# A change to a kernel

A Trainium2 kernel in raw Bass. Each change is traced through the code before it is run; then its result is given, and at the end why.

## The inputs

From the reference program:

~~~python
D_MODEL = 1024
BATCH = 1
SEQ = 512
DEPTH = 2
CTX_LEN = 256
GRID_W = 64
N_MIXERS = 3
EPS = 1e-6
ROPE_THETA = 10000.0
GLA_HEADS = 4
GLA_DK = D_MODEL // 2 // GLA_HEADS
GLA_DV = D_MODEL // GLA_HEADS
GLA_GATE_RANK = 16
GLA_TAU = 16.0
GLA_CHUNK = 64
DIFF_HD = 64
DIFF_HEADS = D_MODEL // (2 * DIFF_HD)
DIFF_QBLOCK = 128
SSD_DINNER = 2 * D_MODEL
SSD_HEADDIM = 64
SSD_HEADS = SSD_DINNER // SSD_HEADDIM
SSD_STATE = 128
SSD_GROUPS = 4
SSD_CONV = 5
SSD_CHUNK = 128
PEER_KEYS = 128
PEER_EXPERTS = PEER_KEYS * PEER_KEYS
PEER_HEADS = 8
PEER_DKEY = 256
PEER_TOPK = 16
PEER_CHUNK = 128
kernel_name = "hybrid_gla_diffattn_ssd_peer_dit"
~~~

The reference program's inputs, by name, type and shape:

~~~text
x: float32 [1, 512, 1024]
c: float32 [1, 1024]
ctx: float32 [1, 256, 1024]
c_ctx: float32 [1024]
norm1_g: float32 [2, 1024]
norm2_g: float32 [2, 1024]
w_mod: float32 [2, 1024, 6144]
b_mod: float32 [2, 6144]
peer_wq: float32 [2, 1024, 2048]
peer_subkeys: float32 [2, 2, 128, 128]
peer_u: float32 [2, 16384, 1024]
peer_v: float32 [2, 16384, 1024]
gla_w_in: float32 [1, 1024, 3104]
gla_w_alpha: float32 [1, 2, 16, 512]
gla_b_alpha: float32 [1, 2, 512]
gla_norm_g: float32 [1, 256]
gla_w_out: float32 [1, 1024, 1024]
diff_w_in: float32 [1, 1024, 3072]
diff_lambda: float32 [1, 4, 64]
diff_norm_g: float32 [1, 128]
diff_w_out: float32 [1, 1024, 1024]
ssd_w_in: float32 [0, 1024, 5184]
ssd_conv_w: float32 [0, 5, 3072]
ssd_conv_b: float32 [0, 3072]
ssd_dt_bias: float32 [0, 2, 32]
ssd_a_log: float32 [0, 2, 32]
ssd_d: float32 [0, 32]
ssd_norm_g: float32 [0, 2048]
ssd_w_out: float32 [0, 2048, 1024]
final_g: float32 [1024]
~~~

## The kernel

This version passes the check below. Parts that the changes do not touch are left out, as marked.

~~~python
import itertools
import math
from contextlib import ExitStack
import numpy as np
import concourse.bass as bass
from concourse import mybir
from concourse.alu_op_type import AluOpType as ALU
F32 = mybir.dt.float32
F32R = mybir.dt.float32r
U32 = mybir.dt.uint32
ACT = mybir.ActivationFunctionType
AX = mybir.AxisListType
ds = bass.ds
P = 128
D = 1024
C = D // P
NCTX = 256
NLAT = 512
T = NCTX + NLAT
CTX, LAT = (0, NCTX, 0), (NCTX, NLAT, 1)
DEPTH = 2
EPS = 1e-6
# ... lines 23 to 26 left out
LEVELS = 7
# ... lines 28 to 31 left out
BACKWARD = list(range(CTX_CHUNKS))[::-1] + list(range(CTX_CHUNKS, CHUNKS))[::-1]
NMASK = 2 * LEVELS + 1
HD = 64
DIFF_HEADS = D // (2 * HD)
GRID_W = 64
LAMBDA_INIT = 0.8 - 0.6 * math.exp(-0.3 * 1)
HEADS = 8
KEYS = 128
TOPK = 16
PAIRS = HEADS * TOPK
CAND = 10 * 8
SEARCHED = (0, 0)
U_SLOTS, V_SLOTS = 4, 8
SPARSE_TILES = (3, 2)
GROUP = 2
QUAD = 4
TURN_UNITS = 2 * KEYS // QUAD
# ... lines 49 to 84 left out
def rope_tables():
    n = HD // 4
    freqs = np.float32(10000.0) ** (-np.arange(n, dtype=np.float32) / np.float32(n))
    rows = NLAT // GRID_W
# ... lines 89 to 101 left out
class Chain:
    def __init__(self, sem):
        self.sem, self.base, self.n, self.turn = sem, 0, 0, None
    def loop(self, turn, per):
        self.turn, self.per = turn, per
    def inc(self, ins):
        ins.then_inc(self.sem, 1)
        self.n += 1
    def wait(self, engine):
        at = self.base + self.n
        engine.wait_ge(self.sem, at if self.turn is None else self.turn * self.per + at)
    def done(self, engine, ins):
        self.inc(ins)
        self.wait(engine)
# ... lines 116 to 119 left out
def build(nc, a, out):
    ctx = ExitStack()
    with ctx:
        def sem(name):
            return ctx.enter_context(nc.semaphore(name))
        def sb(name, width, dt=F32):
            return ctx.enter_context(nc.sbuf_tensor(name, [P, width], dt))
        B = Names()
        B.a, B.out = a, out
        held, kept, B.used = {}, {}, []
        def stage_sem(name):
            if name not in held:
                held[name] = sem(name)
            B.used.append(held[name])
            return held[name]
        def kept_sem(name):
            if name not in kept:
                kept[name] = sem(name)
            return kept[name]
        B.sem, B.kept = stage_sem, kept_sem
        B.u_in, B.v_in = ([sem(f"peer_{x}_row_in{s}") for s in range(n)] for x, n in (("u", U_SLOTS), ("v", V_SLOTS)))
        B.rows_before = 0
        B.u_rows = [nc.dram_tensor(f"u_rows{layer}", (KEYS * KEYS, D), F32, kind="Internal").ap() for layer in range(DEPTH)]
        B.ps = ctx.enter_context(nc.psum_tensor("ps", [P, 8, 512], F32))
        B.h = sb("hidden", C * T)[:, :].rearrange("p (c t) -> p c t", c=C)
        with nc.sbuf_tensor("mixer_in_parts", [P, C * T], F32R) as whole:
            B.x_r = whole[:, :].rearrange("p (c t) -> p c t", c=C)
        B.x = sb("mixer_in", C * T)[:, :].rearrange("p (c t) -> p c t", c=C)
        B.mod = sb("modulation", DEPTH * 6 * C * 2)[:, :].rearrange("p (l k c s) -> p l k c s", l=DEPTH, k=6, s=2)
        small = sb("small", 4 * C + C + 5 * 2)
        B.gains = small[:, 0:5 * C].rearrange("p (n c) -> p n c", n=5)
        B.mod_bias = sb("mod_bias", DEPTH * 6 * C)[:, :]
        B.cond = sb("cond", 2 * C)[:, :].rearrange("p (c s) -> p c s", s=2)
        B.ident = sb("identity", P)
        B.ones = sb("ones", P)
        with nc.sbuf_tensor("mixer_arena", [P, MIXER_ARENA], F32) as whole:
            B.mixer_arena = whole
        with nc.sbuf_tensor("expert_rows", [P, (U_SLOTS + V_SLOTS) * D], F32) as whole:
            rows = whole[:, :].rearrange("p (s d) -> p s d", d=D)
            B.u_ring, B.v_ring = rows[:, 0:U_SLOTS, :], rows[:, U_SLOTS:, :]
        B.xr = sb("ffn_in_parts", 2 * C * T, F32R)[:, :].rearrange("p (s c t) -> p s c t", s=2, c=C)
        with nc.sbuf_tensor("spare_arena", [P, PART_ARENA], F32) as whole:
            B.spare_arena = whole
        B.part_arena = sb("part_arena", PART_ARENA, F32R)
        B.best = sb("best", BEST)
        with nc.sbuf_tensor("peer_part_arena", [P, PEER_ARENA], F32R) as whole:
            B.peer_arena_r = whole
        B.peer_arena = sb("peer_arena", PEER_ARENA)
        B.g_dram = nc.dram_tensor("gates", (T // TG, P, KEYS * TG), F32, kind="Internal").ap()
        def make(stage, *args):
            B.used = []
            made = stage(B, *args)
            made["used"] = B.used
            return made
        B.start_loads = [(B.h, a["hidden"]), (small[:, 0:5 * C], a["gains"])]
        stages = [make(modulation)]
        for layer, segs in ((0, (CTX, LAT)), (1, (LAT,))):
            project = make(project_out, a["gla_w_out"] if layer == 0 else a["diff_w_out"], segs[0][0], layer, segs)
            mixer = make(gla if layer == 0 else attention, project["ahead"])
            keys = make(product_keys, layer, segs)
            stages += [make(norm, layer, B.gains[:, layer], 0, 1, (CTX, LAT), 0, mixer["ahead"]),
                       mixer, project,
                       make(norm, layer, B.gains[:, 2 + layer], 3, 4, segs, SPARSE_TILES[layer], keys["ahead"]),
                       keys, make(peer, layer, segs)]
        stages += [make(norm, 1, B.gains[:, 4], None, None, (LAT,))]
        seen = set()
        for stage in stages:
            stage["again"] = [s for s in stage["used"] if s.name in seen]
            seen |= {s.name for s in stage["used"]}
        out_written = sem("out_written")
        stage_done, cleared = sem("stage_done"), sem("cleared")
        def run(engine, which):
            def meet():
                engine.drain().then_inc(stage_done, 1)
                meetings.append(1)
                engine.wait_ge(stage_done, 5 * len(meetings))
            meetings, clears = [], []
            for stage in stages:
                if which == "sync":
                    for s in stage["again"]:
                        engine.sem_clear(s).then_inc(cleared, 1)
                clears.extend(stage["again"])
                if stage["again"]:
                    engine.wait_ge(cleared, len(clears))
                    engine.drain()
                if which in stage:
                    stage[which](engine)
# ... lines 207 to 217 left out
        def _(dve):
            dve.memset(B.ones[:, :], 1.0)
# ... lines 220 to 226 left out
class Arena:
    def __init__(self, ap):
        self.ap, self.at = ap, 0
    def take(self, width, dt=None):
        v = self.ap[:, self.at:self.at + width]
        self.at += width
        return v if dt is None else v.bitcast(dt)
class ModTiles:
    def __init__(self, B, arenas, name, first, per, at):
        self.B, self.first, self.per = B, first, per
        self.w = [ar.take(per * C * P).rearrange("p (m c n) -> p m c n", m=per, c=C) for ar in arenas]
        self.out = at.rearrange("p (m s) -> p m s", s=2)
        self.w_in = [B.sem(f"{name}_w_in{s}") for s in range(2)]
        self.used, self.summed, self.added = (B.sem(f"{name}_{x}") for x in ("w_used", "summed", "added"))
    def load(self, sp, n, slot):
        sp.wait_ge(self.used, n + 1)
# ... lines 243 to 245 left out
    def multiply(self, pe, n, slot, at):
# ... lines 247 to 251 left out
        mm.then_inc(self.used, 1)
    def add(self, dve, n, tiles):
        at = ds(self.first + n * tiles, tiles)
        dve.tensor_tensor(self.B.mod.rearrange("p l k c s -> p (l k c) s")[:, at, :], self.out[:, 0:tiles, :],
                          self.B.mod_bias[:, at].unsqueeze(2).to_broadcast([P, tiles, 2]), ALU.add).then_inc(self.added, 1)
class RowTurner:
    def __init__(self, B, first, count, inside, outside):
        self.first, self.count, self.inside, self.outside = first, count, inside, outside
        self.src = [B.a["peer_u"][layer] for layer in range(DEPTH)]
        self.dst = [x.rearrange("(j b p) (s e) -> j s p b e", j=KEYS // QUAD, b=4, s=2) for x in B.u_rows]
        self.loaded = [B.sem(f"turn_loaded{s}") for s in range(len(inside))]
        self.stored = [B.sem(f"turn_stored{s}") for s in range(len(outside))]
        self.turned = B.sem("turn_turned")
    def load(self, queue, n):
        s = n % len(self.inside)
        layer, at = divmod(self.first + n, TURN_UNITS)
        quad, half = divmod(at, 2)
        for r in (0, 2, 1, 3):
            queue.dma_start(self.inside[s][32 * r:32 * r + 32, :].rearrange("p (a n) -> p a n", a=4),
                            self.src[layer][QUAD * quad + r, :, 4 * half:4 * half + 4, :].rearrange("(a p) c i -> p a (c i)", a=4)
# ... lines 272 to 286 left out
    def follow(self, queue, n):
        layer, at = divmod(self.first + n, TURN_UNITS)
        quad, half = divmod(at, 2)
        for x in range(2):
            t = (2 * n + x) % len(self.outside)
            queue.wait_ge(self.turned, 4 * n + 2 * x + 2)
            queue.dma_start(self.dst[layer][quad, half][:, 2 * x:2 * x + 2, :], self.outside[t].rearrange("p (b e) -> p b e", b=2)
# ... lines 294 to 300 left out
def modulation(B):
    QUADS = 2 * C // 4
    ar = Arena(B.mixer_arena)
# ... lines 304 to 306 left out
    out = B.ps[:, QUADS, 0:4 * C].rearrange("p (m s) -> p m s", s=2)
    cond_in, cond_ready, start_in, summed, moved, turned = (
        B.sem(x) for x in ("cond_in", "cond_ready", "start_in", "summed", "moved", "turn_turned"))
    w_in = [B.sem(f"tile_in{n}") for n in range(QUADS)]
    def sync(sp):
        sp.dma_start(raw, B.a["cond"]).then_inc(cond_in, 16)
        sp.dma_start(B.mod_bias, B.a["b_mod"]).then_inc(cond_in, 16)
        for n in range(QUADS):
            at = slice(4 * n, 4 * n + 4)
            sp.dma_start(w[:, at].rearrange("p m c n -> p m (c n)"), B.a["w_mod"][at].rearrange("m p c n -> p m (c n)")
                         ).then_inc(w_in[n], 16)
            if n == 0:
                sp.dma_start(B.ident[:, :], B.a["ident"]).then_inc(cond_in, 16)
        for to, at in B.start_loads:
            sp.dma_start(to, at).then_inc(start_in, 16)
        sp.wait_ge(start_in, 16 * len(B.start_loads))
    def tensor(pe):
        def turn(n):
            pe.wait_ge(moved, n + 1)
            for m in range(4 * n, 4 * n + 4):
                mm = pe.transpose(out[:, m, :], across[:, m * P:m * P + P], B.ident[0:2, 0:2])
            mm.then_inc(turned, 1)
        pe.wait_ge(cond_ready, 1)
        pe.wait_ge(cond_in, 48)
        for n in range(QUADS):
            pe.wait_ge(w_in[n], 16)
            for c in range(C):
                mm = pe.matmul(B.ps[0:2, n, :], B.cond[:, c, :], w[:, 4 * n:4 * n + 4, c, :], start=c == 0, stop=c == C - 1)
            mm.then_inc(summed, 1)
            if n:
                turn(n - 1)
        turn(QUADS - 1)
    def scalar(act):
        act.wait_ge(cond_in, 48)
        act.activation(B.cond, raw, ACT.Silu).then_inc(cond_ready, 1)
        for n in range(QUADS):
            act.wait_ge(summed, n + 1)
            act.copy(across[:, 4 * n * P:(4 * n + 4) * P], B.ps[0:2, n, :]).then_inc(moved, 1)
    def vector(dve):
        dve.wait_ge(cond_in, 48)
        dve.wait_ge(turned, QUADS)
        dve.tensor_tensor(B.mod.rearrange("p l k c s -> p (l k c) s")[:, 0:2 * C, :], out,
                          B.mod_bias[:, 0:2 * C].unsqueeze(2).to_broadcast([P, 2 * C, 2]), ALU.add)
    return {"sync": sync, "tensor": tensor, "scalar": scalar, "vector": vector}
def norm(B, layer, gain, shift, scale, segs, split=0, ahead=None):
    dst = B.x
    ar = Arena(B.peer_arena if split else B.mixer_arena)
# ... lines 354 to 394 stand in the diff
                mm.then_inc(row_mm, 1)
    def vector(dve):
        chain = Chain(chain_s)
        if shift is not None:
            chain.inc(dve.scalar_tensor_tensor(out=factor, in0=B.mod[:, layer, scale], scalar=1.0,
                                               in1=gain.unsqueeze(2).to_broadcast([P, C, 2]),
# ... lines 401 to 433 stand in the diff
    return {"sync": sync, "scalar": scalar, "tensor": tensor, "vector": vector}
def gla(B, project_ahead):
    H, DV2 = GLA_HEADS, GLA_DV // P
    ar = Arena(B.mixer_arena)
    oT = ar.take(C * T).rearrange("p (c t) -> p c t", c=C)
    wqkg = ar.take(C * 512).rearrange("p (c n) -> p c n", c=C)
    wv = ar.take(C * GLA_DV).rearrange("p (c n) -> p c n", c=C)
    wlo = ar.take(C * 2 * GLA_RANK).rearrange("p (c n) -> p c n", c=C)
    lo = ar.take(T)
    walpha = ar.take(2 * 512).rearrange("p (d n) -> p d n", d=2)
    sums = [ar.take((LEVELS + 2) * P) for _ in range(2)]
    masks = ar.take(NMASK * P)
    q, k = ([ar.take(T) for _ in range(2)] for _ in range(2))
    v = [ar.take(CHUNKS * GLA_DV).rearrange("p (n v) -> p n v", n=CHUNKS) for _ in range(2)]
    la = [ar.take(2 * CHUNKS * P) for _ in range(2)]
    dec = ar.take((2 * LEVELS + 2) * P)
    dec_f, dec_b = dec[:, 0:(LEVELS + 2) * P], dec[:, (LEVELS + 2) * P:]
    masked, pT = ar.take(NMASK * P), ar.take(P)
    dec_e = [ar.take(2 * P) for _ in range(2)]
    q_f, k_d, k_t = ar.take(P), ar.take(P), ar.take(P)
    q_b = ar.take(T)
    s_f = [ar.take(GLA_DV) for _ in range(2)]
    s_b = ar.take(CHUNKS * GLA_DV).rearrange("p (n v) -> p n v", n=CHUNKS)
    o = ar.take(DV2 * T).rearrange("p (v t) -> p v t", v=DV2)
    sq = masked[:, 0:DV2 * T].rearrange("p (v t) -> p v t", v=DV2)
    ms, r, tmp = dec[:, 0:T], dec[:, T:2 * T], masked[:, 0:T]
    ngain = ar.take(DV2)
    LOW = 2 * GLA_RANK + 1
    ps = B.ps
    MOD = 4 * C // H
    BESIDE = [range(MOD * s // CHUNKS, MOD * (s + 1) // CHUNKS) for s in range(CHUNKS)]
    mod = ModTiles(B, (ar, ar), "mod", 2 * C, 1, ps[:, 7, 0:2 * MOD])
    names = ("const_in", "w_in", "wv_in", "lo_mm", "lo_ev", "u_mm", "u_ev", "z_chain", "z_act", "la_ok", "passed",
             "eb_mm", "eb_ok", "kd_ok", "kt_mm", "kt_ok", "st_mm", "st_ok",
             "ex_mm", "ex_ok", "rf_ok", "rb_ok", "sc_mm", "sc_read", "pt_ok", "fkt_mm", "fkt_ok", "fst_mm", "fst_ok",
             "o_mm", "o_ev", "sq_ok", "ms_mm", "ms_ok", "root_ok", "silu_ok", "head_ok", "dve_chain")
    (const_in, w_in, wv_in, lo_mm, lo_ev, u_mm, u_ev, z_chain, z_act, la_ok, passed,
     eb_mm, eb_ok, kd_ok, kt_mm, kt_ok, st_mm, st_ok,
     ex_mm, ex_ok, rf_ok, rb_ok, sc_mm, sc_read, pt_ok, fkt_mm, fkt_ok, fst_mm, fst_ok,
     o_mm, o_ev, sq_ok, ms_mm, ms_ok, root_ok, silu_ok, head_ok, dve_chain) = (
        B.kept("gla_" + x) if x in ("const_in", "w_in", "wv_in") else B.sem(x) for x in names)
    NB = len(BACKWARD) - 1
    scale = P ** -0.5
    Q, K, G0, G1, V, Z = range(6)
    UNITS = [(K, CTX), (Z, (1, 0)), (Q, CTX), (Z, (1, 1)), (G0, CTX), (Z, (0, 0)), (G1, CTX), (Z, (0, 1)),
             (K, LAT), (Q, LAT), (G0, LAT), (G1, LAT), (V, 0), (V, 1), (V, 2)]
# ... lines 480 to 482 left out
    LAST_QKG = max(u for u, (what, _) in enumerate(UNITS) if what < V)
    QK_DONE = 1 + max(n for n, (what, _) in enumerate(x for x in UNITS if x[0] != Z) if what in (Q, K))
# ... lines 485 to 496 left out
    turner = RowTurner(B, 0, BEFORE + UNITS_OF_HEAD * H, [rows_in[:, s * 2 * D:s * 2 * D + 2 * D] for s in range(2)],
                       [rows_in[:, 4 * D + s * D:5 * D + s * D] for s in range(2)])
    hidden_in = B.sem("hidden_in")
    def heads(engine, head):
        for h in range(H):
            head(h, h % 2, h == 0, h == H - 1)
    def block(ap, level, half):
        return ap.rearrange("p (n two w) -> p n two w", two=2, w=1 << level)[:, :, half, :]
# ... lines 505 to 508 left out
    def ahead(sp):
# ... lines 510 to 514 left out
        sp.dma_start(sums[0], B.a["range_sums"][0]).then_inc(const_in, 16)
        sp.dma_start(sums[1], B.a["range_sums"][1]).then_inc(const_in, 16)
        sp.dma_start(masks, B.a["gla_masks"]).then_inc(const_in, 16)
        sp.dma_start(ngain, B.a["gla_norm_g"]).then_inc(const_in, 16)
    def sync(sp):
        turner.begin(sp)
        for m in range(2):
            mod.load(sp, m, m)
# ... lines 523 to 530 left out
        for h in range(H):
            at = BEFORE + UNITS_OF_HEAD * h
            for s in range(CHUNKS):
                for m in BESIDE[s]:
                    if MOD * h + m + 2 < MOD * H:
                        mod.load(sp, MOD * h + m + 2, m % 2)
# ... lines 537 to 553 left out
    def tensor(pe):
        def products(h, what, part, bank):
# ... lines 556 to 562 left out
            s0, m, _ = part
            return [(ps[:, bank, 0:m], wqkg[:, c, what * P:what * P + P], B.x[:, c, s0:s0 + m], c == 0, c == C - 1)
# ... lines 565 to 582 left out
        def mean_square(h):
            pe.wait_ge(sq_ok, h + 1)
            for n, (s0, m, _) in enumerate((CTX, LAT)):
                for v2 in range(DV2):
                    mm = pe.matmul(ps[:, 2 + n, 0:m], B.ones[:, :], sq[:, v2, s0:s0 + m], start=v2 == 0, stop=v2 == DV2 - 1)
            mm.then_inc(ms_mm, 1)
        def head(h, par, first, last):
            def edge_sums(s):
                c = BACKWARD[s]
                pe.matmul(ps[:, s % 2, 0:2 * P], la[par][:, (CHUNKS + c) * P:(CHUNKS + c + 1) * P],
                          sums[1][:, LEVELS * P:], start=True, stop=True).then_inc(eb_mm, 1)
            def level_sums(c):
                left, right = la[par][:, c * P:c * P + P], la[par][:, (CHUNKS + c) * P:(CHUNKS + c + 1) * P]
                pe.matmul(ps[:, 0, :], left, sums[0][:, 0:512], start=True, stop=True)
                pe.matmul(ps[:, 1, :], left, sums[0][:, 512:1024], start=True, stop=True)
                pe.matmul(ps[:, 2, 0:P], left, sums[0][:, 1024:1152], start=True, stop=True)
                pe.matmul(ps[:, 2, P:512], right, sums[1][:, 0:384], start=True, stop=True)
                pe.matmul(ps[:, 3, :], right, sums[1][:, 384:896], start=True, stop=True).then_inc(ex_mm, 1)
            pe.wait_ge(la_ok, NZ * h + NZ)
            edge_sums(0)
            for s in range(CHUNKS):
# ... lines 604 to 614 left out
                if s < NB:
                    pe.wait_ge(kd_ok, NB * h + s + 1)
                    pe.transpose(ps[:, 5, 0:P], k_d, B.ident[:, :]).then_inc(kt_mm, 1)
                for m in BESIDE[s]:
                    mod.multiply(pe, MOD * h + m, m % 2, m)
# ... lines 620 to 627 left out
            pe.wait_ge(mod.added, h + 1)
            for c in FORWARD:
# ... lines 630 to 635 left out
                if c < CHUNKS - 1:
                    pe.transpose(ps[:, 5, 0:P], k_d, B.ident[:, :]).then_inc(fkt_mm, 1)
# ... lines 638 to 656 left out
                for n in range(DV2):
                    half = slice(n * P, n * P + P)
# ... lines 659 to 667 left out
        for n, (s0, m, _) in enumerate((CTX, LAT)):
# ... lines 669 to 671 left out
        pe.sem_inc(mod.used, 2)
# ... lines 673 to 677 left out
    def scalar(act):
        def unit(h, par, u):
# ... lines 680 to 682 left out
            if what == Z:
                to = la[par][:, half_chunks(part)]
                n = place(h, u) * 2
                act.activation(to, ps[:, bank, 0:3 * P], ACT.Abs).then_inc(z_chain, 1)
                act.wait_ge(z_chain, n - 1)
                act.activation(to, to, ACT.Exp, scale=-1.0).then_inc(z_chain, 1)
                act.wait_ge(z_chain, n)
                act.activation(to, to, ACT.Ln, bias=1.0).then_inc(z_act, 1)
            elif what == V:
                act.copy(v[par][:, 2 * part:2 * part + 2, :].rearrange("p n v -> p (n v)"), ps[:, bank, :]).then_inc(u_ev, 1)
            elif what in (Q, K):
                s0, m, _ = part
                act.mul((q, k)[what][par][:, s0:s0 + m], ps[:, bank, 0:m], scale if what == Q else 1.0).then_inc(u_ev, 1)
            else:
                s0, m, _ = part
                act.sem_inc(passed, 1)
                act.copy(oT[:, ds(DV2 * h + what - G0, 1), s0:s0 + m].squeeze(1), ps[:, bank, 0:m]).then_inc(u_ev, 1)
        def root(h):
            act.wait_ge(ms_ok, h + 1)
            act.activation(r, ms, ACT.Sqrt).then_inc(root_ok, 1)
        def silu(h):
            act.wait_ge(u_ev, NP * h + NP)
            act.sem_inc(passed, 1)
            g = oT[:, ds(DV2 * h, DV2), :]
            act.activation(g, g, ACT.Silu).then_inc(silu_ok, 1)
        def head(h, par, first, last):
            def edge_decays(s):
# ... lines 710 to 712 left out
                act.activation(dec_e[s % 2], ps[:, s % 2, 0:2 * P], ACT.Exp, scale=1.0 / GLA_TAU).then_inc(eb_ok, 1)
            def level_decays(c):
# ... lines 715 to 721 left out
                act.activation(dec_f, flat[:, 0:cut], ACT.Exp, scale=1.0 / GLA_TAU).then_inc(ex_ok, 1)
                act.activation(dec_b, flat[:, cut:], ACT.Exp, scale=1.0 / GLA_TAU).then_inc(ex_ok, 1)
            edge_decays(0)
            for s in range(CHUNKS):
                if s < NB:
                    edge_decays(s + 1)
                    act.wait_ge(kt_mm, NB * h + s + 1)
                    act.copy(k_t, ps[:, 5, 0:P]).then_inc(kt_ok, 1)
# ... lines 730 to 737 left out
            for c in FORWARD:
                if c < CHUNKS - 1:
                    act.wait_ge(fkt_mm, (CHUNKS - 1) * h + c + 1)
                    act.copy(k_t, ps[:, 5, 0:P]).then_inc(fkt_ok, 1)
# ... lines 742 to 746 left out
                act.copy(o[:, :, c * P:c * P + P], ps[:, 7, 0:GLA_DV].rearrange("p (v t) -> p v t", v=DV2)).then_inc(o_ev, 1)
            act.wait_ge(o_ev, CHUNKS * h + CHUNKS)
            act.activation(sq, o, ACT.Square).then_inc(sq_ok, 1)
        act.wait_ge(lo_mm, 1)
        for n, (s0, m, _) in enumerate((CTX, LAT)):
            ins = act.copy(lo[0:LOW - 1, s0:s0 + m], ps[0:LOW - 1, n, 0:m])
        ins.then_inc(lo_ev, 1)
# ... lines 754 to 758 left out
    def vector(dve):
        chain = Chain(dve_chain)
        def log_gates(h, par, u):
            dve.wait_ge(z_act, place(h, u))
            to = la[par][:, half_chunks(UNITS[u][1])]
            dve.scalar_tensor_tensor(out=to, in0=ps[:, unit_bank(par, u), 0:3 * P], scalar=0.0, in1=to,
                                     op0=ALU.min, op1=ALU.subtract).then_inc(la_ok, 1)
        def finish(h):
# ... lines 767 to 769 left out
            dve.tensor_scalar(ms[:, NCTX:], ps[:, 3, :], 1.0 / GLA_DV, EPS, ALU.mult, ALU.add).then_inc(ms_ok, 1)
# ... lines 771 to 783 left out
            chain.wait(dve)
# ... lines 785 to 790 left out
        def head(h, par, first, last):
# ... lines 792 to 795 left out
            for s, c in enumerate(BACKWARD):
# ... lines 797 to 805 left out
                if s < NB:
                    dve.wait_ge(st_mm, NB * h + s + 1)
                    to = s_b[:, BACKWARD[s + 1], :]
                    if s == 0:
                        dve.tensor_copy(to, ps[:, 5, P:P + GLA_DV]).then_inc(st_ok, 1)
                    else:
                        dve.wait_ge(st_ok, NB * h + s)
                        dve.scalar_tensor_tensor(out=to, in0=s_b[:, c, :], scalar=e[:, 0:1],
                                                 in1=ps[:, 5, P:P + GLA_DV], op0=ALU.mult, op1=ALU.add).then_inc(st_ok, 1)
# ... lines 815 to 820 left out
            dve.wait_ge(mod.used, MOD * h + MOD + 2)
            mod.add(dve, h, MOD)
            turner.turn(dve, BEFORE + UNITS_OF_HEAD * h + CHUNKS)
            for c in FORWARD:
                here = slice(c * P, c * P + P)
# ... lines 826 to 835 left out
                dve.tensor_tensor(q_f, q[par][:, here], dec_f[:, TO_START * P:TO_START * P + P], ALU.mult).then_inc(rf_ok, 1)
# ... lines 837 to 840 left out
                if c < CHUNKS - 1:
                    dve.wait_ge(fst_mm, (CHUNKS - 1) * h + c + 1)
                    to = s_f[(c + 1) % 2]
                    if c == 0:
                        dve.tensor_copy(to, ps[:, 5, P:P + GLA_DV]).then_inc(fst_ok, 1)
                    else:
                        dve.wait_ge(fst_ok, (CHUNKS - 1) * h + c)
                        dve.scalar_tensor_tensor(out=to, in0=s_f[c % 2], scalar=dec_f[:, TO_START * P + P - 1:TO_START * P + P],
                                                 in1=ps[:, 5, P:P + GLA_DV], op0=ALU.mult, op1=ALU.add).then_inc(fst_ok, 1)
                dve.wait_ge(sc_read, CHUNKS * h + c + 1)
                dve.tensor_reduce(pT, masked.rearrange("p (n i) -> p i n", n=NMASK), AX.X, ALU.add).then_inc(pt_ok, 1)
# ... lines 852 to 859 left out
        for _ in finish(H - 1):
            pass
    def gpsimd(pool):
        def head(h, par, first, last):
            pool.wait_ge(u_ev, NP * h + QK_DONE)
            for c in FORWARD:
                here = slice(c * P, c * P + P)
                pool.wait_ge(ex_ok, 2 * CHUNKS * h + 2 * c + 2)
                for n in range(LEVELS):
                    at = dec_b[:, n * P:n * P + P]
                    pool.tensor_tensor(block(at, n, 0), block(q[par][:, here], n, 0), block(at, n, 0), ALU.mult)
                    ins = pool.tensor_tensor(block(at, n, 1), block(k[par][:, here], n, 1), block(at, n, 1), ALU.mult)
                ins.then_inc(rb_ok, 1)
        heads(pool, head)
    return {"ahead": ahead, "sync": sync, "tensor": tensor, "scalar": scalar, "vector": vector, "gpsimd": gpsimd}
def project_out(B, w_dram, t_first, layer, segs):
    ar = Arena(B.mixer_arena)
# ... lines 877 to 880 left out
    summed, added = (B.sem(x) for x in ("summed", "added"))
# ... lines 882 to 888 left out
    def sync(sp):
        turner.begin(sp)
        for n in range(C):
            if n + OUT_SLOTS < C:
                sp.wait_ge(summed, n + 1)
# ... lines 894 to 897 left out
    def tensor(pe):
        for n in range(C):
            pe.wait_ge(w_in[n % OUT_SLOTS], 16 * (w_before + n // OUT_SLOTS + 1))
            pe.wait_ge(added, n + 1)
# ... lines 902 to 905 left out
            mm.then_inc(summed, 1)
    def vector(dve):
        dve.sem_inc(added, 2)
        for n in range(C):
            for m in turns(n):
                turner.turn(dve, m)
            dve.wait_ge(summed, n + 1)
            for (s0, m, which) in segs:
                h = B.h[:, n, s0:s0 + m]
                ins = dve.scalar_tensor_tensor(out=h, in0=B.ps[:, 2 * (n % 2) + which, 0:m],
                                               scalar=B.mod[:, layer, 2, n, which:which + 1], in1=h, op0=ALU.mult, op1=ALU.add)
            ins.then_inc(added, 1)
    return {"ahead": ahead, "sync": sync, "tensor": tensor, "vector": vector}
def attention(B, project_ahead):
    H, QT, KT = DIFF_HEADS, NLAT // P, T // P
    ar = Arena(B.mixer_arena)
# ... lines 922 to 929 left out
    o, sq, ms, r, tmp = (ar.take(NLAT) for _ in range(5))
    stat = [[ar.take(8) for _ in range(2)] for _ in range(2)]
    lam_in, lam, ngain = ar.take(4 * HD), ar.take(8), ar.take(1)
    ps = B.ps
# ... lines 934 to 936 left out
    (const_in, w_in0, w_in1, u_mm, u_ev, turn_mm, turn_read, cos_chain, qk_ok, s_mm, max_ok,
     exp_ok, p_ok, at_mm, at_ev, o_mm, o_ev, o_used, sq_ok, ms_mm, ms_ok, root_ok,
     lam_a, lam_b, lam_chain, soft_chain, finish_chain) = (
        B.kept("att_" + x) if x in ("const_in", "w_in0", "w_in1") else B.sem(x) for x in names)
# ... lines 941 to 950 left out
    UNITS = [range(5 * h, 5 * h + 5) for h in range(H)]
# ... lines 952 to 962 left out
    def ahead(sp):
        weights(sp, 0)
        for to, name in ((cos, "cos"), (sin, "sin"), (swap, "swap"), (lam_in, "diff_lambda"), (ngain, "diff_norm_g")):
            sp.dma_start(to, B.a[name]).then_inc(const_in, 16)
# ... lines 967 to 984 left out
    def tensor(pe):
        def unit(n, par, u):
# ... lines 987 to 1008 left out
            else:
                col, s0, m = {Q: (0, NCTX, NLAT), KL: (P, NCTX, NLAT), KC: (P, 0, NCTX)}[u]
# ... lines 1011 to 1014 left out
        def mean_square(h):
            pe.wait_ge(sq_ok, h + 1)
            pe.matmul(ps[:, MS_BANK, :], B.ones[:, :], sq, start=True, stop=True).then_inc(ms_mm, 1)
        def scores(h, par, t):
            for m in range(2):
# ... lines 1020 to 1022 left out
                mm.then_inc(s_mm, 1)
# ... lines 1024 to 1068 left out
    def scalar(act):
        def unit(n, par, u):
# ... lines 1071 to 1075 left out
            to = {Q: raw[0], KL: raw[1], KC: k[par][:, 0:NCTX], V0: v[par][:, 0:4, :].rearrange("p n v -> p (n v)"),
                  V1: v[par][:, 4:6, :].rearrange("p n v -> p (n v)")}[u]
            act.copy(to, ps[:, BANK[u], 0:NLAT if u in (Q, KL, V0) else NCTX]).then_inc(u_ev, 1)
        def root(h):
            act.wait_ge(ms_ok, h + 1)
            act.activation(r, ms, ACT.Sqrt).then_inc(root_ok, 1)
        def exps(h, t):
            if t >= 2 or h:
                act.wait_ge(at_mm, QT * h + t - 1)
            for m in range(2):
                act.wait_ge(max_ok, 2 * QT * h + 2 * t + m + 1)
                act.activation(p[t % 2][m].rearrange("p (n k) -> p n k", n=2), ps[:, 2 * m:2 * m + 2, 0:384], ACT.Exp,
                               bias=stat[t % 2][m][:, 1:2], scale=HD ** -0.5,
                               accum_out=stat[t % 2][m][:, 2:3]).then_inc(exp_ok, 1)
        def head(h, par, first, last):
            if first:
                exps(h, 0)
            for t in range(QT):
# ... lines 1094 to 1105 left out
                act.copy(aT[:, 4:6, t * P:t * P + P], ps[:, 5, 0:2 * P].rearrange("p (n k) -> p n k", n=2)).then_inc(at_ev, 1)
# ... lines 1107 to 1111 left out
            act.copy(o, ps[:, 7, :]).then_inc(o_ev, 1)
            act.wait_ge(o_ev, h + 1)
            act.activation(sq, o, ACT.Square).then_inc(sq_ok, 1)
# ... lines 1115 to 1119 left out
    def vector(dve):
        soft, fin, lam_steps = Chain(soft_chain), Chain(finish_chain), Chain(lam_chain)
        def unit(n, par, u):
# ... lines 1123 to 1130 left out
            to = q[par] if z == 0 else k[par][:, NCTX:]
            dve.tensor_tensor(to, raw[z], turned[z], ALU.add).then_inc(qk_ok, 1)
        def finish(h):
            fin.loop(h, 5)
            dve.wait_ge(ms_mm, h + 1)
            dve.tensor_scalar(ms, ps[:, MS_BANK, :], 1.0 / (2 * HD), EPS, ALU.mult, ALU.add).then_inc(ms_ok, 1)
# ... lines 1137 to 1150 left out
        def maxima(h, t):
            for m in range(2):
                st = stat[t % 2][m]
                dve.wait_ge(s_mm, 2 * QT * h + 2 * t + m + 1)
                soft.done(dve, dve.tensor_reduce(st[:, 0:1], ps[:, 2 * m:2 * m + 2, 0:384], AX.XY, ALU.max))
                dve.tensor_scalar(st[:, 1:2], st[:, 0:1], -HD ** -0.5, None, ALU.mult).then_inc(max_ok, 1)
        def head(h, par, first, last):
# ... lines 1158 to 1160 left out
            for t in range(QT):
                s0, s1 = stat[t % 2]
# ... lines 1163 to 1166 left out
                dve.scalar_tensor_tensor(out=p[t % 2][0], in0=p[t % 2][0], scalar=s0[:, 3:4], in1=p[t % 2][1],
                                         op0=ALU.mult, op1=ALU.add).then_inc(p_ok, 1)
# ... lines 1169 to 1185 left out
        dve.sem_inc(lam_a, 1)
# ... lines 1187 to 1192 left out
        for _ in finish(H - 1):
# ... lines 1194 to 1199 left out
    ar = Arena(B.peer_arena)
    ar.at = PEER_ARENA - 4 * PAIRS
# ... lines 1202 to 1204 left out
    at = (slice(None),) * n
# ... lines 1206 to 1210 left out
def product_keys(B, layer, segs):
    t0, n_tok = segs[0][0], sum(seg[1] for seg in segs)
    tiles = n_tok // P
    top, top_key = best_of(B, tiles)
    top_key = top_key.bitcast(U32)
    ar, parts = Arena(B.peer_arena), Arena(B.part_arena)
# ... lines 1217 to 1225 left out
    const_in, iota_in, w_high, w_split, q_mm, q_ev, s_mm, s_ev, chain_s, passed = (
        B.kept("keys_const_in") if x == "const_in" else B.sem(x) for x in names)
    ps = B.ps
# ... lines 1229 to 1234 left out
    Q_BANK = (0, 6)
    def settle(dve):
        dve.sem_inc(passed, 1)
    def load(sp, j, z):
        sp.dma_start(w_raw[z], B.a["peer_wq"][layer, j].rearrange("p c n -> p (c n)")).then_inc(w_in[z], 16)
    def ahead(sp):
        sp.dma_start(keys, B.a["subkeys"][layer]).then_inc(const_in, 16)
        for z in range(2):
            load(sp, z, z)
    def sync(sp):
        sp.dma_start(counted, B.a["iota"]).then_inc(iota_in, 16)
        for j in range(2, 2 * HEADS):
            sp.wait_ge(w_split, j + 1)
            load(sp, j, j % 2)
    def tensor(pe):
        def project(j, z):
            pe.wait_ge(w_split, j + 3)
# ... lines 1252 to 1258 left out
        def score(j, z):
# ... lines 1260 to 1264 left out
            mm.then_inc(s_mm, 1)
        pe.sem_inc(q_mm, 2)
        pe.wait_ge(const_in, 16 * layer + 16)
# ... lines 1268 to 1276 left out
    def scalar(act):
        act.sem_inc(q_ev, 2)
        def split_w(j, z):
            act.wait_ge(w_in[z], 8 * j - 8 * z + 16 + w_before)
            act.wait_ge(q_mm, j + 1)
            act.copy(w[z][:, 0].rearrange("p c n -> p (c n)"), w_raw[z]).then_inc(w_high, 1)
        def take(j, z):
            act.wait_ge(s_ev, j + 1)
            act.wait_ge(q_mm, j + 3)
            for (s0, m, which) in segs:
                ins = act.copy(q[z][:, s0 - t0:s0 - t0 + m], ps[:, Q_BANK[z] + which, 0:m])
            ins.then_inc(q_ev, 1)
# ... lines 1289 to 1296 left out
    def gpsimd(pool):
        pool.sem_inc(w_split, 2)
        with pool.Fori(0, HEADS) as i:
            for z in range(2):
                pool.wait_ge(w_high, 2 * i + z + 1)
                pool.tensor_tensor(w[z][:, 1].rearrange("p c n -> p (c n)"), w_raw[z],
                                   w[z][:, 0].rearrange("p c n -> p (c n)").bitcast(F32), ALU.subtract).then_inc(w_split, 1)
    def vector(dve):
        chain = Chain(chain_s)
        dve.sem_inc(s_ev, 2)
# ... lines 1307 to 1309 left out
        chain.base, chain.n = chain.n, 0
        with dve.Fori(0, HEADS) as i:
            chain.loop(i, 2 * (5 * tiles + 2) + 10 * len(ahead_tiles))
            for z in range(2):
                dve.wait_ge(s_mm, 2 * i + z + 1)
# ... lines 1315 to 1320 left out
                chain.wait(dve)
# ... lines 1322 to 1325 left out
                chain.wait(dve)
                dve.sem_inc(s_ev, 1)
                for t in range(tiles):
                    chain.inc(dve.max(last[t], rest[:, t, :]))
                chain.wait(dve)
# ... lines 1331 to 1333 left out
                chain.wait(dve)
# ... lines 1335 to 1337 left out
                chain.wait(dve)
            if ahead_tiles:
                settle(dve)
                low, high = ([x[:, 8 * half:8 * half + 8] for x in won] for half in range(2))
# ... lines 1342 to 1346 left out
                chain.wait(dve)
# ... lines 1348 to 1350 left out
                chain.wait(dve)
# ... lines 1352 to 1355 left out
                chain.wait(dve)
# ... lines 1357 to 1359 left out
                chain.wait(dve)
# ... lines 1361 to 1363 left out
                chain.wait(dve)
# ... lines 1365 to 1370 left out
def peer(B, layer, segs):
    t0, n_tok = segs[0][0], sum(seg[1] for seg in segs)
    tiles, ns = n_tok // P, SPARSE_TILES[layer]
    nd = tiles - ns
    dense_tok, rows_at = nd * P, t0 + nd * P
    steps = ns * PAIRS
    LOT = 8
# ... lines 1378 to 1383 left out
    u_ring, v_ring, ps = B.u_ring, B.v_ring, B.ps
    ar, spare = Arena(B.peer_arena), Arena(B.spare_arena)
# ... lines 1386 to 1392 left out
    diag = [ar.take(P) for _ in range(V_SLOTS)]
# ... lines 1394 to 1400 left out
    at = ar.at
# ... lines 1402 to 1404 left out
    MOD = 6 * C
    mod = ModTiles(B, (ar, Arena(y_tok[1])), "mod", 6 * C, 1, ps[:, 5, 0:2 * MOD]) if layer == 0 else None
    ar.at = at
# ... lines 1408 to 1413 left out
    parts.at = ar.at
    u_high = [parts.take(C * P).rearrange("p (c i) -> p c i", c=C) for _ in range(2)]
    parts.at = at
# ... lines 1417 to 1429 left out
     s_mm, act_ok, wt_ok, y_mm, x_split, u_rounded, u_split, back_mm, added, y_ev) = (B.sem(x) for x in names)
    g_out, g_in = (g_out0, g_out1), (g_in0, g_in1)
    u_in, v_in = ([B.sem(f"{x}_in{s}") for s in range(BUFS)] for x in ("tile", "v"))
    u_row_in, v_row_in, before = B.u_in, B.v_in, B.rows_before
# ... lines 1434 to 1437 left out
    ORDER = [nd] + list(range(nd)) + list(range(nd + 1, tiles))
    BESIDE = [1] * (nd - 1) + [ns - 1]
    EXP_AT = [(8,) if x == 1 else (4, 10) for x in BESIDE]
    def which(tile):
# ... lines 1442 to 1453 left out
        first = 2 if s == 0 else next(j for j in range(KEYS) if (s + 1) * PER_TILE in groups_of(j)) + 3
# ... lines 1455 to 1503 left out
    def tensor(pe):
        def spread(a):
# ... lines 1506 to 1592 left out
    def scalar(act):
# ... lines 1594 to 1601 left out
        def gate_columns(n):
            act.wait_ge(row_ok, n + 1)
            for t in range(LOT):
                at = n % LOTS * LOT + t
                ins = act.activation(col[n % 2][:, t, :], col[n % 2][:, t, :], ACT.Copy, scale=turned[:, 2, at:at + 1])
# ... lines 1607 to 1613 left out
        def take(n):
            lots = TG // LOT
            to, at = out[n // lots % 2], n % lots * LOT
            if n % lots == 0 and n // lots >= 2:
                act.wait_ge(g_out[n // lots % 2], 16 * (n // lots // 2))
            for half in range(2):
                act.wait_ge(g_mm, 2 * n + half + 1)
                act.copy(to[:, :, at + 4 * half:at + 4 * half + 4].rearrange("p j t -> p t j"),
                         ps[:, half, :].rearrange("p (t j) -> p t j", t=4)).then_inc(g_ev, 1)
# ... lines 1623 to 1666 left out
    def vector(dve):
        chain = Chain(chain_s)
        def settle():
            dve.sem_inc(passed, 1)
        def search(n):
            here, best, best_j = top[:, ORDER[n]], kept[n % 2], kept_j[n % 2]
# ... lines 1673 to 1699 left out
        def decode(n, part, parts):
            here_key = top_key[:, ORDER[n]]
            some, some_h = (slice(x * part // parts, x * (part + 1) // parts) for x in (PAIRS, HEADS))
# ... lines 1703 to 1763 left out
        def products(a):
            for k in range(GROUP * a, GROUP * a + GROUP):
                s, m = divmod(k, PAIRS)
                dve.wait_ge(u_row_in[k % U_SLOTS], 16 * ((before + k) // U_SLOTS) + 16)
                rows = u_ring[:, k % U_SLOTS, :].rearrange("p (c d) -> p c d", c=C)
# ... lines 1769 to 1775 left out
        def spread(a):
# ... lines 1777 to 1779 left out
            for k in range(GROUP * a, GROUP * a + GROUP):
                m = k % PAIRS
                to, rows, w = y_tok[s % 2], v_ring[:, k % V_SLOTS, :], share[s % 2][:, m:m + 1]
# ... lines 1783 to 1800 left out
        def add_back(tile, c, x):
            here = B.h[:, c, t0 + tile * P:t0 + tile * P + P]
# ... lines 1803 to 1807 left out
        for _ in choose(0):
            pass
        ahead = 0
        for piece, _ in enumerate(choose(1)):
# ... lines 1812 to 1870 left out
def rows(w):
# ... lines 1872 to 1921 left out
~~~

## The check

Each version is built for the chip and then run in the instruction-level simulator with its race detector on. The run must end, and the outputs must be finite and agree with the reference within bounds. A version can fail by a data race, a semaphore race, a deadlock, NaN or inf, wrong values, a read of memory that it has not written, or a refusal by the build. The simulator fills memory that was never written with NaN and refuses most reads of bytes that still belong to an earlier tile. The race detector takes semaphore waits and drains, with what follows from them, as order. Queue order serves between TensorE's matmuls and transposes, except in the row-tile case below; on another engine it does not order a compute instruction's write after an earlier compute instruction's read, whatever the distance. It also counts as data races, when nothing orders them, two engines on one PSUM bank and 32-partition quadrant, reads included; two matmuls from different row tiles of one tiling mode into one bank and quadrant; and two Pool instructions in which different Q7 cores both read or both write the same 16 partitions, the cores being counted from each operand's start partition. A wait on an engine's compute instruction covers its earlier compute instructions. Most reads of SBUF or PSUM bytes last written under another tensor's name are refused, padding included.

## Change 1, to the kernel above

~~~diff
--- before.py
+++ after.py
@@ -354,41 +354,69 @@
     if split:
         ar.take(KEYS_AHEAD)
     t0, n = segs[0][0], sum(s[1] for s in segs)
-    sq = [ar.take(T) for _ in range(2)]
-    ms, r, tmp = ar.take(T), ar.take(T), ar.take(T)
+    tiles = n // P
+    sq = [ar.take(n) for _ in range(4)]
+    acc = [ar.take(n) for _ in range(2)]
+    ms, r, tmp = ar.take(tiles), ar.take(tiles), ar.take(tiles)
     factor = ar.take(C * 2).rearrange("p (c s) -> p c s", s=2)
-    used, squared, root, chain_s, scaled, shifted, high, low, row_mm, row_ev = (
-        B.sem(x) for x in ("used", "squared", "root", "chain", "scaled", "shifted", "high", "low", "row_mm", "row_ev"))
+    diag = sq[0].rearrange("p (n t) -> p n t", n=tiles)
+    squared, added, summed, root, chain_s, scaled, shifted, high, low, row_mm, row_ev, diag_ok, spread_mm = (
+        B.sem(x) for x in ("squared", "used", "moved", "root", "chain", "scaled", "shifted", "high", "low", "row_mm", "row_ev",
+                           "diag_ok", "s_mm"))
+    row_act_ev = B.sem("w_split")
     rows_at = t0 + n - split * P
+    sums = B.ps[:, 0:tiles, 0:1].squeeze(2)
+    spread = B.ps[:, 6:8, :].rearrange("p b t -> p (b t)")
+    HALVES = ((0, 1, 2), (3, 4, 5, 6))
+    ON_SCALAR = (5, 6, 7)
+    def here(c):
+        return B.h[:, c, t0:t0 + n]
+    def take_rows(engine, c):
+        engine.wait_ge(row_mm, c + 1)
+        return dst[:, c, rows_at:t0 + n], B.ps[:, 2 + c % 3, 0:split * P]
     def scalar(act):
-        for c in range(C):
-            act.wait_ge(used, c + 1)
-            act.activation(sq[c % 2][:, t0:t0 + n], B.h[:, c, t0:t0 + n], ACT.Square).then_inc(squared, 1)
-        act.wait_ge(chain_s, 2 if len(segs) == 1 else 3)
-        act.activation(r[:, t0:t0 + n], ms[:, t0:t0 + n], ACT.Sqrt).then_inc(root, 1)
+        for c in range(C - 1):
+            if c >= 4:
+                act.wait_ge(added, c - 3)
+            act.activation(sq[c % 4], here(c), ACT.Square).then_inc(squared, 1)
+        act.wait_ge(chain_s, 3)
+        act.activation(r, ms, ACT.Sqrt).then_inc(root, 1)
         if shift is not None:
             for c in range(C):
                 act.wait_ge(scaled, c + 1)
                 for (s0, m, which) in segs:
                     ins = act.activation(dst[:, c, s0:s0 + m], dst[:, c, s0:s0 + m], ACT.Identity,
-                                         bias=B.mod[:, layer, shift, c, which:which + 1])
+                                         bias=B.mod[:, layer, shift, c, which:which + 1],
+                                         scale=factor[:, c, which:which + 1])
                 ins.then_inc(shifted, 1)
                 if split:
                     act.wait_ge(shifted, c + 1)
                     act.copy(B.xr[:, 0, c, t0:t0 + n], dst[:, c, t0:t0 + n]).then_inc(high, 1)
+            if split:
+                for c in ON_SCALAR:
+                    act.wait_ge(low, c + 1)
+                    to, rows = take_rows(act, c)
+                    act.copy(to, rows).then_inc(row_act_ev, 1)
     def tensor(pe):
-        pe.sem_inc(used, 2)
-        for c in range(C):
-            pe.wait_ge(squared, c + 1)
-            for (s0, m, which) in segs:
-                mm = pe.matmul(B.ps[:, which, 0:m], B.ones[:, :], sq[c % 2][:, s0:s0 + m],
-                               start=c == 0, stop=c == C - 1)
-            mm.then_inc(used, 1)
+        for half in range(2):
+            pe.wait_ge(added, (3, C - 1)[half])
+            for tile in range(tiles):
+                mm = pe.matmul(B.ps[:, tile, 0:1], acc[half][:, tile * P:tile * P + P], B.ones[:, 0:1],
+                               start=half == 0, stop=half == 1)
+        mm.then_inc(summed, 1)
+        pe.wait_ge(diag_ok, 1)
+        for at in range(0, tiles, 4):
+            some = min(4, tiles - at)
+            mm = pe.matmul(spread[:, at * P:(at + some) * P], B.ones[:, :], diag[:, at:at + some, :], start=True, stop=True)
+        mm.then_inc(spread_mm, 1)
         if split:
             for c in range(C):
                 pe.wait_ge(shifted, c + 1)
                 if c >= 3:
-                    pe.wait_ge(row_ev, c - 2)
+                    if c - 3 in ON_SCALAR:
+                        pe.wait_ge(row_act_ev, c - 2 - ON_SCALAR[0])
+                    else:
+                        pe.wait_ge(row_ev, c - 2)
                 for tile in range(split):
                     mm = pe.transpose(B.ps[:, 2 + c % 3, tile * P:tile * P + P],
                                       dst[:, c, rows_at + tile * P:rows_at + tile * P + P], B.ident[:, :])
@@ -401,33 +429,45 @@
                                                op0=ALU.add, op1=ALU.mult))
         else:
             chain.inc(dve.tensor_copy(factor, gain.unsqueeze(2).to_broadcast([P, C, 2])))
-        dve.wait_ge(used, C + 2)
-        for (s0, m, which) in segs:
-            chain.inc(dve.tensor_scalar(ms[:, s0:s0 + m], B.ps[:, which, 0:m], 1.0 / D, EPS, ALU.mult, ALU.add))
+        chain.done(dve, dve.tensor_tensor(acc[0], here(C - 1), here(C - 1), ALU.mult))
+        for half, some in enumerate(HALVES):
+            for c in some:
+                dve.wait_ge(squared, c + 1)
+                if c == HALVES[1][0]:
+                    dve.sem_inc(added, 1)
+                    continue
+                if c:
+                    dve.wait_ge(added, c)
+                first = sq[c % 4 - 1] if c == HALVES[1][1] else acc[half]
+                dve.tensor_tensor(acc[half], first, sq[c % 4], ALU.add).then_inc(added, 1)
+        dve.wait_ge(summed, 1)
+        chain.inc(dve.tensor_scalar(ms, sums, 1.0 / D, EPS, ALU.mult, ALU.add))
         dve.wait_ge(root, 1)
-        refined_reciprocal(dve, chain, r[:, t0:t0 + n], ms[:, t0:t0 + n], tmp[:, t0:t0 + n])
+        chain.wait(dve)
+        chain.done(dve, dve.reciprocal(r, r))
+        chain.done(dve, dve.tensor_tensor(tmp, r, r, ALU.mult))
+        chain.done(dve, dve.tensor_tensor(tmp, tmp, ms, ALU.mult))
+        chain.done(dve, dve.tensor_scalar(tmp, tmp, -0.5, 1.5, ALU.mult, ALU.add))
+        chain.done(dve, dve.tensor_tensor(r, r, tmp, ALU.mult))
+        dve.tensor_tensor(diag, B.ident[:, :].unsqueeze(1).to_broadcast([P, tiles, P]),
+                          r.unsqueeze(2).to_broadcast([P, tiles, P]), ALU.mult).then_inc(diag_ok, 1)
+        dve.wait_ge(spread_mm, 1)
         for c in range(C):
-            for (s0, m, which) in segs:
-                ins = dve.scalar_tensor_tensor(out=dst[:, c, s0:s0 + m], in0=B.h[:, c, s0:s0 + m],
-                                               scalar=factor[:, c, which:which + 1], in1=r[:, s0:s0 + m],
-                                               op0=ALU.mult, op1=ALU.mult)
+            if shift is None:
+                ins = dve.scalar_tensor_tensor(out=dst[:, c, t0:t0 + n], in0=here(c), scalar=factor[:, c, 0:1],
+                                               in1=spread[:, 0:n], op0=ALU.mult, op1=ALU.mult)
+            else:
+                ins = dve.tensor_tensor(dst[:, c, t0:t0 + n], here(c), spread[:, 0:n], ALU.mult)
             ins.then_inc(scaled, 1)
         if split:
             for c in range(C):
                 dve.wait_ge(high, c + 1)
                 dve.tensor_tensor(B.xr[:, 1, c, t0:t0 + n], dst[:, c, t0:t0 + n],
                                   B.xr[:, 0, c, t0:t0 + n].bitcast(F32), ALU.subtract).then_inc(low, 1)
-                dve.wait_ge(low, c + 1)
-                dve.wait_ge(row_mm, c + 1)
-                ins = dve.tensor_copy(dst[:, c, rows_at:t0 + n], B.ps[:, 2 + c % 3, 0:split * P])
-                ins.then_inc(row_ev, 1)
-    def refined_reciprocal(dve, chain, r, ms, tmp):
-        chain.wait(dve)
-        chain.done(dve, dve.reciprocal(r, r))
-        chain.done(dve, dve.tensor_tensor(tmp, r, r, ALU.mult))
-        chain.done(dve, dve.tensor_tensor(tmp, tmp, ms, ALU.mult))
-        chain.done(dve, dve.tensor_scalar(tmp, tmp, -0.5, 1.5, ALU.mult, ALU.add))
-        chain.done(dve, dve.tensor_tensor(r, r, tmp, ALU.mult))
+                if c not in ON_SCALAR:
+                    dve.wait_ge(low, c + 1)
+                    to, rows = take_rows(dve, c)
+                    dve.tensor_copy(to, rows).then_inc(row_ev, 1)
     def sync(sp):
         if ahead:
             ahead(sp)
~~~

### Trace

1. Hunks in order.
 - Setup: `sq` becomes four tiles of width n, `acc` two; `ms, r, tmp` shrink to `tiles` columns; `diag` aliases `sq[0]`. Semaphores are renamed (`added` is "used", `summed` is "moved", `spread_mm` is "s_mm", `row_act_ev` is "w_split", `diag_ok`). `sums` is column 0 of banks 0..tiles-1; `spread` is banks 6 and 7.
 - scalar: seven squares, Sqrt on [P, tiles], Identity with scale and bias, row copies for c = 5, 6, 7.
 - tensor: ones-column matmuls, spread matmuls, changed row waits.
 - vector: accumulation under `added`, reciprocal steps, `diag`, scaling from PSUM, row copies for c = 0..4.

2. Space. With n = 768 and tiles = 6 the new total is 6·768 + 18 + 16 = 4642 columns, against 5·768 + 16 = 3856. In gla `oT` takes 6144 columns first, so the printed `ahead` tiles (`sums`, `masks`, `ngain`) lie above 4642. Attention's first takes and the PEER_ARENA size are left out, so those limits cannot be formed.

3. PSUM sums. Each tile has its own bank 0..5, `start=half == 0` opens the group and `stop=half == 1` ends it. Out is [128, 1], lhsT is [128, 128] of `acc`, rhs is `B.ones[:, 0:1]`: column `tile` holds token sums by partition. No two groups share a bank, so the Trainium skill's PSUM warning about one group clearing another's written bits does not apply.

4. Spread. diag[p, n, t] = ident[p, t]·r[p, n]; ones.T @ diag gives r of token nP+t on every partition. At = 0 writes 512 columns of bank 6; at = 4 writes 256 of bank 7; with tiles = 4 only bank 6 is written. Each matmul stays within one bank. VectorE then reads `spread[:, 0:n]` as its only PSUM input. `spread_mm` is on the last matmul and covers the first. Closed.

5. Chain counts. `factor` makes 1, the h7 square makes 2 with a wait at 2, `ms` makes 3. Sqrt waits for `chain_s` 3. VectorE waits `root` 1 before the in-place reciprocal, and `chain.done` separates every later step, so `r` is complete before `diag`. The counts agree.

6. Values. ScalarE computes factor·(h·r) + shift per segment, with `which` choosing the column; both operands are [P, 1] SBUF pointers, which ACTIVATE allows. `factor` was covered by the chain wait at 2, and `scaled` carries that to ScalarE. The final norm uses `factor[:, c, 0:1]`, whose two columns are equal.

7. Rows. PE at c = 3..7 tests c-3 = 0..4, never in ON_SCALAR, and waits `row_ev` 1..5, exactly the five VectorE copies. ScalarE copies c = 5, 6, 7 from banks 4, 2, 3 after `low` c+1 and `row_mm` c+1. Its earlier read of `dst` for `high` is ordered through `high`, the subtraction and `low`. All Identity work precedes the row copies on that queue, so no cycle forms.

8. `diag` over `sq[0]`: the last reader of `sq[0]` is the c = 4 addition, which brings `added` to 5; VectorE itself waits for 5 at c = 5. Ordered.

9. Counting `added`, VectorE by hand:
 - c = 0: waits `squared` 1, adds `sq[0]`, completion gives 1.
 - c = 1: waits `added` 1, adds `sq[1]`, completion gives 2.
 - c = 2: waits `added` 2, then issues `dve.tensor_tensor(acc[half], first, sq[c % 4], ALU.add).then_inc(added, 1)`.
 - c = 3: waits `squared` 4, then runs `dve.sem_inc(added, 1)` and `continue`.
 - c = 4: waits `added` 4, writes acc[1] = sq[3] + sq[0]; then 5, 6 and 7 follow.
 The end total is 7, and PE's second wait at C-1 = 7 needs all of them.

10. Is the third increment the c = 2 addition? The line `if c: dve.wait_ge(added, c)` stands below the `continue`, so nothing at c = 3 waits for `added` 3. The wait that is there, `squared` 4, comes from `sq[3]`, whose square ScalarE issues with no wait on `added`; it may be met long before. At that point `added` is 2 and the c = 2 addition may still be running. The Trainium skill's PSUM page states that semaphore operations are sequencer instructions, which wait only for prior instructions to be dispatched, and that such a trailing increment is not a completion signal. So `sem_inc` can make `added` 3 before `acc[0]` includes `sq[2]`.

11. Who relies on 3? PE: `pe.wait_ge(added, (3, C - 1)[half])` gives 3, then reads `acc[0]` for all tiles. ScalarE: c = 6 waits `added` 3, then overwrites `sq[2]`, which the c = 2 addition reads. Either wait can be met by the `sem_inc` or by the addition's completion. Does a later wait repair it? VectorE's wait for 4 at c = 4 orders only VectorE's own later work, not PE's first matmuls nor ScalarE's write. Could the rule that a wait on an instruction covers earlier ones help? It serves where the increment signals an engine instruction's completion; a bare sequencer increment gives no such signal by the page's account.

12. Is this a setup increment like `pe.sem_inc(q_mm, 2)`? That one precedes the work counted. Inside product_keys the printed `dve.sem_inc(s_ev, 1)` follows `chain.wait(dve)`, a completion wait; here none stands before it.

13. Weighing. Arithmetic, banks, rows and clears hold as printed. The one fault is the value 3 of `added`, reachable by two different increments with nothing ordering them, in every norm stage. It should show first as a semaphore race, with the data race on `acc[0]` and `sq[2]` as its consequence. Remaining doubt is whether the detector counts the VectorE `sem_inc` as ordered behind the addition. The forecast is a semaphore race.

Verdict before the run: it fails with a semaphore race (chance of passing: 36 in 100).

### Result

The version failed with a semaphore race.

~~~text
SemaphoreRace: Activation (I-26731) waits for semaphore $191 used >= 3, which can be met by DVE (I-17687) (incremented it to 3) and also by DVE (I-17689) (incremented it to 4): on hardware the wait may pass after either.
~~~

## Trying a fix

Step 10 found this. `added` is named "used"; the Activation wait for 3 is the c = 6 square's. I-17687 is most likely the c = 2 addition and I-17689 the `sem_inc` to 4. The repair tried here is to order that `sem_inc` after the addition's completion.

~~~diff
--- before.py
+++ after.py
@@ -434,9 +434,9 @@
             for c in some:
                 dve.wait_ge(squared, c + 1)
+                if c:
+                    dve.wait_ge(added, c)
                 if c == HALVES[1][0]:
                     dve.sem_inc(added, 1)
                     continue
-                if c:
-                    dve.wait_ge(added, c)
                 first = sq[c % 4 - 1] if c == HALVES[1][1] else acc[half]
                 dve.tensor_tensor(acc[half], first, sq[c % 4], ALU.add).then_inc(added, 1)
~~~

At c = 3 VectorE now waits for `added` 3, which only the c = 2 addition can supply, so the increment to 4 follows it. This covers the waits for 3 on ScalarE and PE alike; the total stays 7 and no wait forms a cycle. The remaining risk is a fault hidden so far, chiefly attention's preloaded tiles below column 4642, whose places are left out. Chance of passing: 85 in 100.

The patched version passed the check.

The pass bears out the cause and the patch's order; it was not run on a chip. It cures the fault: the `sem_inc` follows the completed c = 2 addition, so 3 means `acc[0]` is finished. It adds no order among VectorE's additions, since its c = 4 wait for 4 already needed the c = 2 addition. The forecast's worry over attention's tiles guessed at left-out lines, and no fault showed there.

## Why change 1 failed

By the check's rule, for a wait for at least a count and increments of 1, as here, an increment that the wait does not count must be ordered after that wait or after the increments it counts. Before the change, `pe.sem_inc(used, 2)` preceded all the matmuls counted on "used".

A chip could be harmed (not run): the PSUM page of the Trainium skill says sequencer instructions wait only for dispatch, so `sq[2]` could be overwritten, or `acc[0]` read, too early.

The trace in hindsight. The forecast of the trace was right, by the right cause; steps 9 to 11 decided it, and step 11 names the ScalarE wait that the message reports. The result settles step 13's doubt: the detector does not take the `sem_inc` as ordered behind the addition. The data race on `acc[0]` and `sq[2]` that step 13 expected as a consequence was not reported. The arena limits that step 2 could not form rest on left-out lines; the patched version passed with them.

To carry over. For each wait for at least a count, check that every increment which it does not count is ordered after that wait, or after the increments which it counts. A bare `sem_inc` that follows an engine instruction in the queue is not thereby ordered after its completion; a wait for that completion before the `sem_inc` is one way to order it.
